# A change to a kernel

A Trainium2 kernel in raw Bass. Each change is traced through the code before it is run; then its result is given, and at the end why.

## The inputs

From the reference program:

~~~python
D_MODEL = 1024
BATCH = 1
SEQ = 2048
DEPTH = 1
DEC_BATCH = 8
DEC_SEQ = 4
PAST_LEN = 16384
PAGE_SIZE = 128
S5_WIDTH = D_MODEL // 2
S5_GROUP = 16
S5_GROUPS = S5_WIDTH // S5_GROUP
S5_STATE = 64
GLA_HEADS = 4
GLA_KEY_WIDTH = D_MODEL // 4
GLA_VAL_WIDTH = D_MODEL // 2
GLA_DK = GLA_KEY_WIDTH // GLA_HEADS
GLA_DV = GLA_VAL_WIDTH // GLA_HEADS
GLA_GATE_RANK = 16
GLA_TAU = 16.0
GLA_CHUNK = 64
D_FF = 4 * D_MODEL
EPS = 1e-6
OFF_U = 0
OFF_Q = OFF_U + S5_WIDTH
OFF_K = OFF_Q + GLA_KEY_WIDTH
OFF_V = OFF_K + GLA_KEY_WIDTH
OFF_R = OFF_V + GLA_VAL_WIDTH
OFF_A = OFF_R + GLA_VAL_WIDTH
OFF_GS = OFF_A + GLA_GATE_RANK
OFF_GG = OFF_GS + D_MODEL
IN_WIDTH = OFF_GG + D_MODEL
kernel_name = "s5_gla_gated_hybrid_step"
_drawn_inputs = setup_inputs
def setup_inputs(seed: int = 0) -> dict:
    key = jax.random.key(seed)
    ks = jax.random.split(key, 32)
    f32 = jnp.float32
    nrm = lambda i, shape, scale: jax.random.normal(ks[i], shape, f32) * scale
    n_idx = jnp.arange(S5_STATE, dtype=f32)[None, :]
    return {
        "x_prompt": nrm(0, (BATCH, SEQ, D_MODEL), 1.0),
        "x_sample": nrm(1, (DEC_BATCH, DEC_SEQ, D_MODEL), 1.0),
        "state_s5_re": nrm(2, (DEC_BATCH, S5_GROUPS, S5_STATE), 1.0),
        "state_s5_im": nrm(3, (DEC_BATCH, S5_GROUPS, S5_STATE), 1.0),
        "state_gla": nrm(4, (DEC_BATCH, GLA_HEADS, GLA_DK, GLA_DV), 0.5),
        "g_mix": 1.0 + nrm(5, (D_MODEL,), 0.02),
        "w_in": nrm(6, (D_MODEL, IN_WIDTH), D_MODEL ** -0.5),
        "lam_re": -0.5 + nrm(7, (S5_GROUPS, S5_STATE), 0.01),
        "lam_im": jnp.pi * n_idx + nrm(8, (S5_GROUPS, S5_STATE), 0.01),
        "log_dt": jax.random.uniform(ks[9], (S5_GROUPS,), f32, math.log(1e-3), math.log(1e-1)),
        "b_re": nrm(10, (S5_GROUPS, S5_STATE, S5_GROUP), (2.0 * S5_GROUP) ** -0.5),
        "b_im": nrm(11, (S5_GROUPS, S5_STATE, S5_GROUP), (2.0 * S5_GROUP) ** -0.5),
        "c_re": nrm(12, (S5_GROUPS, S5_GROUP, S5_STATE), (2.0 * S5_STATE) ** -0.5),
        "c_im": nrm(13, (S5_GROUPS, S5_GROUP, S5_STATE), (2.0 * S5_STATE) ** -0.5),
        "d_skip": nrm(14, (S5_GROUPS, S5_GROUP), 1.0),
        "w_s5_glu": nrm(15, (S5_WIDTH, S5_WIDTH), S5_WIDTH ** -0.5),
        "w_gate_up": nrm(16, (GLA_GATE_RANK, GLA_KEY_WIDTH), GLA_GATE_RANK ** -0.5),
        "b_gate": nrm(17, (GLA_KEY_WIDTH,), 0.01),
        "g_gla_norm": 1.0 + nrm(18, (GLA_DV,), 0.02),
        "w_s5_br": nrm(19, (S5_WIDTH, D_MODEL), S5_WIDTH ** -0.5),
        "w_gla_br": nrm(20, (GLA_VAL_WIDTH, D_MODEL), GLA_VAL_WIDTH ** -0.5),
        "w_out": nrm(21, (D_MODEL, D_MODEL), D_MODEL ** -0.5),
        "g_ffn": 1.0 + nrm(22, (D_MODEL,), 0.02),
        "w_ff1": nrm(23, (D_MODEL, D_FF), D_MODEL ** -0.5),
        "w_ff2": nrm(24, (D_FF, D_MODEL), D_FF ** -0.5),
        "g_final": 1.0 + nrm(25, (D_MODEL,), 0.02),
    }
def setup_inputs(seed=0):
    import zlib
    import numpy as np
    out = dict(_drawn_inputs(seed))
    spreads = {}
    factors = {'lam_re': 4.161, 'b_gate': 8.0, 'g_gla_norm': 8.0, 'g_ffn': 3.249, 'g_final': 2.777}
    for name, (base, spread) in spreads.items():
        noise = np.random.default_rng([zlib.crc32(name.encode()), seed]).standard_normal(out[name].shape)
        drawn = base * np.exp(spread * noise) if base else spread * noise
        out[name] = jnp.asarray(drawn.astype(out[name].dtype))
    for name, factor in factors.items():
        out[name] = (out[name] * factor).astype(out[name].dtype)
    return out
~~~

## The kernel

This version passes the check below. Parts that the changes do not touch are left out, as marked.

~~~python
from contextlib import ExitStack
import concourse.bass as bass
import numpy as np
from concourse import mybir
F32 = mybir.dt.float32
F32R = mybir.dt.float32r
U8 = mybir.dt.uint8
ALU = mybir.AluOpType
ACT = mybir.ActivationFunctionType
P = 128
D_MODEL = 1024
SEQ = 2048
DEC_BATCH, DEC_SEQ = 8, 4
S5_WIDTH, S5_GROUP, S5_GROUPS, S5_STATE = 512, 16, 32, 64
HEADS, DK, DV = 4, 64, 128
# ... lines 16 to 21 left out
DS = DEC_BATCH // HALVES
# ... lines 23 to 26 left out
KT_S = S5_WIDTH // P
WB = 4 * P
RING = 4
RAW = 2
J = 8
PAIRS = S5_GROUPS // 2
NC = TP // J
UC = NC + 2 * DS
YC = NC + DS
EC = NC + 2
C_T, C_PR, C_PI, C_QR, C_QI, C_EC, C_ES = 0, 256, 384, 512, 640, 768, 768 + EC
C_W = 768 + 2 * EC
X_PIECE = 2
CR = 4
C = 128
CHUNKS = TP // C
STEPS = CHUNKS + 1
LEVELS = [64, 32, 16, 8, 4, 2, 1]
NL = len(LEVELS)
DEC_LEVELS = [l for l, s in enumerate(LEVELS) if 2 * s <= DEC_SEQ]
DE_K, DE_Q = NL * 2 * C, (NL + 1) * 2 * C
DE_W = (NL + 2) * 2 * C
IT_A = 0
IT_GLU = IT_A + 6
IT_M1 = IT_GLU + 1
IT_R = IT_M1 + 6
IT_M2 = IT_R + 2
IT_OUT = IT_M2 + 6
IT_FF = IT_OUT + 4
ITERS = IT_FF + 32
FF_GROUPS = D_FF // (4 * P)
GG_ORDER = [2, 3, 4, 5, 6, 7, 0, 1]
JOBS = ([("k", m) for m in range(2)] + [("u", m) for m in range(4)] + [("v", m) for m in range(4)]
        + [("gs", m) for m in range(8)] + [("r", m) for m in range(4)] + [("gg", m) for m in GG_ORDER]
        + [("bg", m) for m in range(5)] + [("glu", m) for m in range(4)] + [("bg", m) for m in range(5, 8)]
        + [("bs", m) for m in range(8)])
JOB = {job: j for j, job in enumerate(JOBS)}
BANK_USES = 3 * len(JOBS) // 2
JOB_AT = {"k": (IT_A * RING + 12, 2, 2), "u": (IT_A * RING, 2, 2), "v": (IT_A * RING + 16, 2, 2),
          "gs": (IT_M1 * RING, 3, 2), "bs": (IT_M1 * RING + 2, 3, 1), "r": (IT_R * RING, 2, 2),
          "gg": (IT_M2 * RING, 3, 2), "bg": (IT_M2 * RING + 2, 3, 1), "glu": (IT_GLU * RING, 1, 1)}
def stored_blocks(job):
    at, step, n = JOB_AT[job[0]]
    return [at + step * job[1] + x for x in range(n)]
LOADS = [IT_A * RING + 8 + x for x in range(4)]
JOB_FIRST = []
for _job in JOBS:
    JOB_FIRST.append(len(LOADS))
    LOADS += stored_blocks(_job)
JOB_FIRST.append(len(LOADS))
LOADS += [IT_OUT * RING + x for x in range(16)]
assert len(LOADS) == IT_FF * RING and sorted(LOADS) == list(range(IT_FF * RING))
HALF_BLOCKS = ITERS * RING
B_JOBS = [("gs", m) for m in range(1, 8)] + [("r", m) for m in range(4)]
B_EACH = 4
C_JOBS = [("gg", m) for m in GG_ORDER[1:]]
def b_block(i):
    return B_JOBS[i // 3], i % 3
def c_blocks(t):
    n = 3 * len(C_JOBS)
    return [(C_JOBS[i // 3], i % 3) for i in range(n * t // PAIRS, n * (t + 1) // PAIRS)]
# ... lines 88 to 93 stand in the diff
A_H, A_H1, A_O, A_Z, A_M = 0, RT, 2 * RT, 3 * RT, 4 * RT
A_G = 5 * RT
A_E, E_W = A_G + 2 * N, 1240
A_END = A_E + E_W
REGIONS = [("h0", A_H, RT), ("h1", A_H1, RT), ("o", A_O, RT), ("z", A_Z, RT), ("m", A_M, RT),
           ("g", A_G, 2 * N), ("e", A_E, E_W)]
X_HI = [A_H, A_Z]
X_LO = [A_H1, A_O]
QKV = [A_Z, A_H1]
WORK = [A_M, A_H]
SIDE = [A_O, A_M]
S_WA, S_WH, S_WL = 0, 1024, 2048
S_LOW, S_GT = 3072, [4112, 0]
S_UP = [5200, 5200 + J * UC]
S_STAGE = [6240, 6240 + N]
S_R3 = 5200
S_DE = [0, DE_W]
S_ATT = 2 * DE_W
S_S0, S_KTM = DE_W, DE_W + 1024
S_Y = 0
S_T, S_W = [4224 + 130 * q for q in range(4)], [4224 + 520 + 130 * q for q in range(2)]
W_R = S5_GROUPS * UC
Q_V = 4 * N
C_SLOT = [C_W * r for r in range(CR)]
E_OS, E_VTS = A_E, A_E + HEADS * DT
E_ST = [A_E + HEADS * DT + 2 * YC * x for x in range(2)]
E_SQ = E_ST[1] + 2 * YC
E_NORM = A_E
E_TH, E_TT, E_SIN, E_SINH, E_COS = (A_E + 144 * x for x in range(5))
E_PRR, E_PIR = A_E + 720, A_E + 848
E_SHIFT = A_E + 976
B_C, B_BB, B_TMP, B_CBD, B_K, B_SKIP = (A_Z + Q_V + x for x in (0, 1024, 1536, 2560, 3584, 2048))
P_STAGE = [A_O, A_Z + Q_V]
T_STAGE = A_M + 4096
ANGLES = 9
SETS = {"q": (1, 1), "gate": (1, 1), "out": (4, 4), "ff": (48, 48)}
SET_BASE, SET_TOTAL = {}, [0, 0]
for _name in SETS:
    SET_BASE[_name] = tuple(SET_TOTAL)
    SET_TOTAL = [a + b for a, b in zip(SET_TOTAL, SETS[_name])]
NORM = [{"x": 0, "ffn": 1, "y": 3}, {"x": 2, "ffn": 4, "y": 5}]
NORM_USED = [{"ffn": 0, "y": 6}, {"ffn": 12}]
SP_X, SP_OG, SP_Z5, SP_O5, SP_MG, SP_H2, SP_ALL = 0, 8, 12, 16, 20, 28, 36
V_MIX, V_FFN, V_FIN, V_BG, V_GLA, V_SEQ = 0, 8, 16, 24, 26, 27
V_ALL = V_SEQ + DS
MAGIC = 12582912.0
PI2_1, PI2_2, PI2_3 = 6.28125, 0.0019350051879882812, 3.019916050e-07
def ff_before(g, part):
    if part == "down":
        return (min(g + 2, FF_GROUPS) if isinstance(g, int) else g + 2), g
    return g, (max(g - 1, 0) if isinstance(g, int) else g - 1)
def ff_set(g, part):
    ups, downs = ff_before(g, part)
    return ups * 2 + downs * 4
def ff_it(g, part):
    ups, downs = ff_before(g, part)
    return ups * 2 + downs * 2
class Arena:
    def __init__(self, tensors):
        self.tensors = tensors
    def find(self, col):
# ... lines 155 to 158 left out
    def __getitem__(self, key):
        rows, span = key
        tensor, start = self.find(span.start)
        return tensor[rows, span.start - start:span.stop - start]
# ... lines 163 to 165 left out
def build(nc, xT, wpack, wa, wgu_d, vec_d, ident_d, masks_d, dmask_d, s5small, b_d, c_d, cbd_d, dcol_d,
          s5dec_d, gladec_d, yT, s5_prompt, gla_prompt, s5_dec_out, gla_dec_out):
    u_dram = nc.dram_tensor("u_scratch", (KT_S, P, J, UC), F32, kind="Internal").ap()
    y_dram = nc.dram_tensor("y_scratch", (KT_S, P, J, YC), F32, kind="Internal").ap()
    c_dram = nc.dram_tensor("s5_constants", (PAIRS, P, C_W), F32, kind="Internal").ap()
    gs_dram = nc.dram_tensor("gate_s5_scratch", (KT_D, P, N), F32, kind="Internal").ap()
    gg_dram = nc.dram_tensor("gate_gla_scratch", (KT_D, P, N), F32, kind="Internal").ap()
    with ExitStack() as ctx:
        slab_at = (nc.sbuf_usable_end - A_END * 4) // 64 * 64
        def regions(kind, dt):
            return Arena([nc.alloc_sbuf_tensor_at(f"{kind}_{name}", [P, width], dt, offset=slab_at + start * 4)
                          for name, start, width in REGIONS])
        fa, ra = regions("f", F32), regions("r", F32R)
        def sb(name, shape, dt=F32):
            return ctx.enter_context(nc.sbuf_tensor(name, shape, dt))
        def sem(name):
            return ctx.enter_context(nc.semaphore(name))
        w_raw = sb("w_raw", [P, RAW, WB])
        w_hi = sb("w_hi", [P, RING, WB], F32R)
        w_lo = sb("w_lo", [P, RING, WB], F32R)
        khT = sb("khT", [P, 256])
        masks = sb("masks", [P, NL * 256 + 512], U8)
        dmask = sb("dmask", [DT, len(DEC_LEVELS) * 32 + 64], U8)
        ident = sb("ident", [P, P])
        ones = sb("ones", [P, P])
        vec = sb("vec", [P, V_ALL])
        wgu = sb("wgu", [RANK, 2 * P])
        dcol = sb("dcol", [P, S5_GROUPS])
        gla_s = sb("gla_s", [P, 2, 2, DV])
        decay = sb("decay", [P, 2, 8])
        s5_carry = sb("s5_carry", [P, 2, PAIRS])
        s5_m8 = sb("s5_m8", [P, PAIRS])
        s5_a4 = sb("s5_a4", [P, 2, PAIRS])
        s5_dec = sb("s5_dec", [P, 2, PAIRS, DS])
        s5_new = sb("s5_new", [P, 2, PAIRS, DS])
        s5_tmp = sb("s5_tmp", [P, 2, PAIRS, DS])
        zero = sb("zero", [P, 1])
        eps = sb("eps", [P, 1])
        sml = sb("s5_small", [P, len(SMALL), PAIRS])
        assert nc.sbuf_base <= slab_at, (nc.sbuf_base, slab_at)
        ps = ctx.enter_context(nc.psum_tensor("ps", [P, 8, 512], F32))
        w_landed = [sem(f"w_landed{s}") for s in range(RAW)]
        w_split = [sem(f"w_split{s}") for s in range(RING)]
        w_used = [sem(f"w_used{s}") for s in range(RING)]
        set_read = [sem("set0_read"), sem("set1_read")]
        dense_done = sem("dense_done")
        dense_read = [sem("dense0_read"), sem("dense1_read")]
        const_landed, s5in_landed, bc_landed, cbd_landed = (sem("const_landed"), sem("s5in_landed"),
                                                            sem("bc_landed"), sem("cbd_landed"))
        masks_landed = sem("masks_landed")
        x_landed = [sem(f"x_landed{n}") for n in range(KT_D // X_PIECE)]
        res_landed, wa_landed = sem("res_landed"), sem("wa_landed")
        ones_ready = sem("ones_ready")
        sq_ready, sq_used, ssum_ready, ms_done = sem("sq_ready"), sem("sq_used"), sem("ssum_ready"), sem("ms_done")
        ms_read, root_ready = sem("ms_read"), sem("root_ready")
        full_ready, hi_ready, split_ready = sem("full_ready"), sem("hi_ready"), sem("split_ready")
        u_pad, u_landed = sem("u_pad"), sem("u_landed")
        u_stored = [sem("u_stored0"), sem("u_stored1")]
        wa_split, low_done, low_ready, gpre_done = sem("wa_split"), sem("low_done"), sem("low_ready"), sem("gpre_done")
        gln_ready, gmin_ready = sem("gln_ready"), sem("gmin_ready")
        dt_ready, trig_in, trig_out = sem("dt_ready"), sem("trig_in"), sem("trig_out")
        q_ready, q_stored, e_ready, e_stored, g_ready = (sem("q_ready"), sem("q_stored"), sem("e_ready"),
                                                         sem("e_stored"), sem("g_ready"))
        tp_done, p_ready, t_ready, tp_stored = sem("tp_done"), sem("p_ready"), sem("t_ready"), sem("tp_stored")
        t_stored = sem("t_stored")
        k_done, k_ready, shift_done = sem("k_done"), sem("k_ready"), sem("shift_done")
        c_landed = [sem(f"c_landed{s}") for s in range(CR)]
        chunk_in_done, chunk_in_read = sem("chunk_in_done"), sem("chunk_in_read")
        state_ready, yrow_done, yrow_read = sem("state_ready"), sem("yrow_done"), sem("yrow_read")
        yrow_stored, yperm_landed, gelu_ready = sem("yrow_stored"), sem("yperm_landed"), sem("gelu_ready")
        s5dec_landed, s5dec_ready, s5dec_stored = sem("s5dec_landed"), sem("s5dec_ready"), sem("s5dec_stored")
        diff_ready, exp_ready, mul_ready = sem("diff_ready"), sem("exp_ready"), sem("mul_ready")
        vt_done, vt_ready, kht_done, kht_ready = sem("vt_done"), sem("vt_ready"), sem("kht_done"), sem("kht_ready")
        level_a_done, level_done, att_ready = sem("level_a_done"), sem("level_done"), sem("att_ready")
        o_done, o_read, sup_done, s_ready = sem("o_done"), sem("o_read"), sem("sup_done"), sem("s_ready")
        s0_landed, ktm_ready, s0_ready, s0_stored = sem("s0_landed"), sem("ktm_ready"), sem("s0_ready"), sem("s0_stored")
        silu_ready, osq_ready, gms_done = sem("silu_ready"), sem("osq_ready"), sem("gms_done")
        gms_read, groot_ready = sem("gms_read"), sem("groot_ready")
        gs_stored = [sem("gs_stored0"), sem("gs_stored1")]
        gg_stored = [sem("gg_stored0"), sem("gg_stored1")]
        gg_landed = [sem(f"gg_landed{m}") for m in range(2, KT_D)]
        gs_landed = [sem(f"gs_landed{m}") for m in range(KT_D)]
        gs_ready = sem("gs_ready")
        hidden_full, hidden_hi, hidden_split = sem("hidden_full"), sem("hidden_hi"), sem("hidden_split")
        y_ready, y_stored, end_stored = sem("y_ready"), sem("y_stored"), sem("end_stored")
        def tile(arena, at, k):
            return arena.at(at + k * N, 0, N)
        def ft(at, k=0):
            return tile(fa, at, k)
        def rt(at, k=0):
            return tile(ra, at, k)
        def hf(at, k=0):
            return tile(ra, at, k).bitcast(F32)
        def fv(at, n):
            return fa[:, at:at + n]
        def cols(tile):
            return [tile[:, 0:352], tile[:, 352:N].rearrange("p (b n) -> p b n", b=2)]
        def psum_cols(s):
            return [ps[:, 3 * s, 0:352], ps[:, 3 * s + 1:3 * s + 3, 0:344]]
        def set_count(half, s, stage, n):
            return half * SET_TOTAL[s] + SET_BASE[stage][s] + n
        def block_bank(job, b):
            return 6 + (3 * JOB[job] + b) % 2
        def block_read(half, job, b):
            n = 3 * JOB[job] + b
            return dense_read[n % 2], half * BANK_USES + n // 2 + 1
        def job_used(half, job):
            last = JOB_FIRST[JOB[job] + 1] - 1
            return w_used[last % RING], half * ITERS + last // RING + 1
        def full_count(half, n):
            return half * (SP_ALL - KT_S - KT_D) + n - (KT_S if n > SP_Z5 else 0)
        def small(name, n=1):
            k = SMALL.index(name)
            return sml[:, k:k + n, :] if n > 1 else sml[:, k, :]
        def rows_of(h):
            return slice(64 * (h % 2), 64 * (h % 2) + 64), h // 2
        def r_tile(half, m):
            return ft(WORK[half] + W_R, m) if m < 3 else ft(SIDE[half] + S_R3)
        def r_tile_lo(half, m):
            return rt(WORK[half] + W_R, m) if m < 3 else rt(SIDE[half] + S_R3)
        def qk_chunk(half, first, c, L):
            at = QKV[half] + first * N
            return fa[:, at:at + 2 * N].rearrange("p (t n) -> p t n", t=2)[:, :, c * C:c * C + L]
        def v_chunk(half, c):
            return E_VTS if c == CHUNKS else QKV[half] + Q_V + c * HEADS * DV
        def o_chunk(half, c):
            return E_OS if c == CHUNKS else QKV[half] + Q_V + c * HEADS * C
        def o_head(half, h):
            at = QKV[half] + Q_V
            return fv(at, CHUNKS * HEADS * C).rearrange("p (c n) -> p c n", c=CHUNKS)[:, :, h * C:(h + 1) * C]
        def by_chunk(tile):
            return tile[:, 0:TP].rearrange("p (c n) -> p c n", c=CHUNKS)
        def two(at, L):
            return fv(at, 2 * L).rearrange("p (t n) -> p t n", t=2)
        def levels(dec):
            return DEC_LEVELS if dec else range(NL)
        def sum_bank(n, b):
            return 3 + b if n == NORM[0]["y"] else 6 + b % 2
        consts = [(vec[:, :], vec_d), (ident[:, :], ident_d), (wgu[:, :], wgu_d), (dcol[:, :], dcol_d)]
        mask_floats = [(fv(A_M, NL * 256 + 512), masks_d),
                       (fa[0:DT, A_M + 4096:A_M + 4096 + dmask.shape[1]], dmask_d)]
# ... lines 307 to 314 stand in the diff
                    sp.dma_start(w_raw[:, g % RAW, :], wpack[LOADS[i]]).then_inc(w_landed[g % RAW], 16)
                with sp.Fori(IT_FF, ITERS) as it:
                    for s in range(RING):
                        sp.wait_ge(w_split[(s - RAW) % RING], half * ITERS + it + (1 if s >= RAW else 0))
                        sp.dma_start(w_raw[:, s % RAW, :], wpack[bass.ds(it * RING + s, 1)].rearrange(
                            "o p n -> p (o n)")).then_inc(w_landed[s % RAW], 16)
        @block.gpsimd
        def _(pool):
            pool.memset(zero[:, :], 0.0)
            pool.drain()
            def split(s, n):
                raw = w_raw[:, s % RAW, :]
                pool.wait_ge(w_landed[s % RAW], (n * (RING // RAW) + s // RAW + 1) * 16)
                if not isinstance(n, int):
                    pool.wait_ge(w_used[s], n)
                pool.tensor_tensor(w_hi[:, s, :], raw, zero[:, :].to_broadcast([P, WB]), ALU.subtract)
                pool.drain()
                pool.tensor_tensor(w_lo[:, s, :], raw, w_hi[:, s, :].bitcast(F32), ALU.subtract
                                   ).then_inc(w_split[s], 1)
            for s in range(RING):
                split(s, 0)
            with pool.Fori(1, HALVES * ITERS) as n:
                for s in range(RING):
                    split(s, n)
        @block.tensor
        def _(pe):
            def set_free(half, s, stage, n):
                pe.wait_ge(set_read[s], set_count(half, s, stage, n))
            def three(out, wh, wl, h, l, first, last):
                pe.matmul(out, wh, h, start=first, stop=False)
                pe.matmul(out, wh, l, start=False, stop=False)
                return pe.matmul(out, wl, h, start=False, stop=last)
            def tiles_of(s, k, total, wh, wl, hi, lo):
                for b, (c0, cn) in enumerate(BLK):
                    ins = three(ps[:, 3 * s + b, 0:cn], wh, wl, hi(k)[:, c0:c0 + cn], lo(k)[:, c0:c0 + cn],
                                k == 0, k == total - 1)
                return ins
            def product(s, blocks, hi, lo):
                for n, (place, it) in enumerate(blocks):
                    pe.wait_ge(w_split[place], it + 1)
                    for q in range(4):
                        last = tiles_of(s, 4 * n + q, 4 * len(blocks), w_hi[:, place, q * P:(q + 1) * P],
                                        w_lo[:, place, q * P:(q + 1) * P], hi, lo)
                    last.then_inc(w_used[place], 1)
            def dense(half, job, b, hi, lo):
                j = JOB[job]
                first, end = JOB_FIRST[j], JOB_FIRST[j + 1]
                c0, cn = BLK[b]
                out = ps[:, block_bank(job, b), 0:cn]
                n = 3 * j + b
                pe.wait_ge(dense_read[n % 2], half * BANK_USES + n // 2)
                for x in range(first, end):
                    place = x % RING
                    if b == 0:
                        pe.wait_ge(w_split[place], half * ITERS + x // RING + 1)
                    for q in range(4):
                        k = 4 * (x - first) + q
                        last = three(out, w_hi[:, place, q * P:(q + 1) * P], w_lo[:, place, q * P:(q + 1) * P],
                                     hi(k)[:, c0:c0 + cn], lo(k)[:, c0:c0 + cn], k == 0, k == 4 * (end - first) - 1)
                    if b == len(BLK) - 1:
                        last.then_inc(w_used[place], 1)
# ... lines 376 to 380 left out
            def row_sums(n, squares):
                pe.wait_ge(ssum_ready, n + 1)
                for b, (c0, cn) in enumerate(BLK):
# ... lines 384 to 409 left out
            def s5_kernel():
# ... lines 411 to 413 left out
                for t in range(PAIRS):
                    out = ps[:, 0, 2 * S5_GROUP * t:2 * S5_GROUP * (t + 1)]
                    pe.matmul(out, fv(G_RE + P * t, P), fv(B_CBD + 2 * S5_GROUP * t, 2 * S5_GROUP), start=True, stop=False)
                    last = pe.matmul(out, fv(G_IM + P * t, P), fv(B_CBD + 512 + 2 * S5_GROUP * t, 2 * S5_GROUP),
# ... lines 418 to 427 left out
            def s5_shifts(js):
                pe.wait_ge(k_ready, 1)
                for j in js:
                    if j >= 4:
                        pe.wait_ge(t_ready, j - 3)
                    w0 = S5_GROUP * (J - 1 - j)
                    pe.matmul(ps[:, j % 4, 0:512], fv(E_SHIFT + w0, P), fv(B_K, 512), start=True, stop=True
                              ).then_inc(shift_done, 1)
            def values(half, m):
# ... lines 437 to 439 left out
                elif half == 0 and m == 0:
                    pe.wait_ge(t_ready, J)
# ... lines 442 to 458 left out
            def gla_levels(half, c):
# ... lines 460 to 462 left out
                for l in levels(dec):
                    for h in (0, 2, 1, 3):
                        rows, t = rows_of(h)
                        col, at = l * 128 + t * (L // 2), de + l * 256 + t * L
                        right = fa[rows, at:at + L].rearrange("p (b two s) -> p b two s", two=2, s=LEVELS[l])[:, :, 1, :]
                        last = pe.matmul(ps[0:L, 2 * (col // 512) + h % 2, col % 512:col % 512 + L // 2],
                                         fa[rows, at:at + L], right, start=True, stop=True)
# ... lines 470 to 473 left out
                for h in (0, 2, 1, 3):
                    rows, t = rows_of(h)
                    last = pe.matmul(ps[0:L, 4 + h % 2, t * L:t * L + L], k[rows, t, :], q[rows, t, :],
                                     start=True, stop=True)
                last.then_inc(level_done, 1)
            def gla_sums(half, c):
# ... lines 480 to 483 left out
                for h in range(HEADS):
                    rows, t = rows_of(h)
                    kk = h * DK
                    last = pe.matmul(ps[rows, 5, 256 + t * DV:256 + (t + 1) * DV], khT[:, kk:kk + DK],
                                     fv(vt + h * DV, DV), start=True, stop=True)
                last.then_inc(sup_done, 1)
            def gla_dec_sums(half):
                pe.wait_ge(ktm_ready, half + 1)
                for s in range(DS):
                    for h in range(HEADS):
                        rows, t = rows_of(h)
                        kk, at = SIDE[half] + S_KTM + s * 256 + h * DK, (s * 2 + t) * DV
                        last = pe.matmul(ps[rows, at // 512, at % 512:at % 512 + DV], fa[0:DT, kk:kk + DK],
                                         fa[0:DT, E_VTS + h * DV:E_VTS + (h + 1) * DV], start=True, stop=True)
                last.then_inc(sup_done, 1)
            def gla_outs(half, c):
# ... lines 500 to 507 left out
                for h in range(HEADS):
                    rows, t = rows_of(h)
# ... lines 510 to 513 left out
                    if dec:
                        pe.matmul(ps[:, bank, o0:o0 + L], vr, att, start=True, stop=False, skip_group_check=True)
                        for s in range(DS):
                            s0, a = SIDE[half] + S_S0 + (s * 2 + t) * DV, s * DEC_SEQ
                            last = pe.matmul(ps[:, bank, o0 + a:o0 + a + DEC_SEQ], fa[rows, s0:s0 + DV],
                                             fa[rows, qq + a:qq + a + DEC_SEQ], start=False, stop=(s == DS - 1),
                                             skip_group_check=True)
                    else:
                        pe.matmul(ps[:, bank, o0:o0 + L], gla_s[rows, c % 2, t, :], fa[rows, qq:qq + L],
# ... lines 523 to 525 left out
            def s5_in(half, t):
                r = t % CR
                pe.wait_ge(c_landed[r], (half * (PAIRS // CR) + t // CR + 1) * 16)
# ... lines 529 to 535 left out
            def s5_rows(half, t):
                pe.wait_ge(state_ready, half * PAIRS + t + 1)
                pe.wait_ge(yrow_read, half * PAIRS + max(t - 1, 0))
                at, st = QKV[half] + C_SLOT[t % CR], E_ST[t % 2]
                for g in range(2):
                    out, rows = ps[:, 2 * (t % 2) + g, 0:YC], slice(64 * g, 64 * g + 64)
                    pe.matmul(out, fv(at + C_T + P * g, P), fv(WORK[half] + (t * 2 + g) * UC, YC), start=True, stop=False)
                    pe.matmul(out, fa[rows, at + C_QR:at + C_QR + P], fa[rows, st:st + YC], start=False, stop=False)
                    last = pe.matmul(out, fa[rows, at + C_QI:at + C_QI + P], fa[rows, st + YC:st + 2 * YC],
# ... lines 545 to 568 left out
            def gate_products(half):
# ... lines 570 to 572 left out
                for t in range(2):
                    s = 1 - t
                    set_free(half, s, "gate", 0)
                    for b, (c0, cn) in enumerate(BLK):
# ... lines 577 to 590 left out
            for half in range(HALVES):
# ... lines 592 to 604 left out
                for m in range(1, KT_S):
                    dense_tile(half, ("u", m), x_hi, x_lo)
                if half == 0:
# ... lines 608 to 617 left out
                    s5_shifts(range(4, J))
# ... lines 619 to 645 left out
                pe.wait_ge(u_landed, (half + 1) * 16 * J)
# ... lines 647 to 664 left out
                for m in range(5):
                    dense_tile(half, ("bg", m), og_hi, og_lo)
                pe.wait_ge(split_ready, half * SP_ALL + SP_Z5 + KT_S)
                for m in range(KT_S):
                    dense_tile(half, ("glu", m), z_hi, z_lo)
                for m in range(5, KT_D):
                    dense_tile(half, ("bg", m), og_hi, og_lo)
                pe.wait_ge(split_ready, half * SP_ALL + SP_O5 + KT_S)
                for m in range(KT_D):
                    dense_tile(half, ("bs", m), z_hi, z_lo)
                pe.wait_ge(yrow_read, (half + 1) * PAIRS)
# ... lines 676 to 700 left out
        def _(act):
# ... lines 702 to 707 left out
            def block_done(half, job, b):
                if b < len(BLK) - 1:
                    act.wait_ge(dense_done, half * 2 * len(JOBS) + 2 * JOB[job] + b + 1)
# ... lines 711 to 723 left out
            def norm_root(n, at):
                for b, (c0, cn) in enumerate(BLK):
# ... lines 726 to 740 left out
            def input_load(half):
                for n, landed in enumerate(x_landed):
# ... lines 743 to 755 left out
            def u_tile(half, m):
                at = SIDE[half] + S_UP[m % 2]
                up = fv(at, J * UC).rearrange("p (j c) -> p j c", j=J)
# ... lines 759 to 761 left out
                for b, (c0, cn) in enumerate(BLK):
                    block_done(half, job, b)
                    pn, src = min(cn, TP - c0), ps[:, block_bank(job, b), 0:cn]
                    last = act.activation(up[:, :, c0 // J:(c0 + pn) // J], src[:, 0:pn].rearrange("p (c j) -> p j c", j=J),
                                          ACT.Copy)
                    if pn < cn:
                        dec = src[:, pn:cn].rearrange("p (q j) -> p j q", j=DEC_SEQ)
                        act.activation(up[:, 0:DEC_SEQ, NC:NC + DS], dec, ACT.Copy)
                        last = act.activation(up[:, DEC_SEQ:J, NC + DS:UC], dec, ACT.Copy)
# ... lines 771 to 788 left out
                act.dma_start(u_dram[m].rearrange("p j c -> p (j c)"), fv(at, J * UC)).then_inc(u_stored[m % 2], 16)
# ... lines 790 to 828 left out
            def s5_kernel_out():
                act.wait_ge(t_ready, J)
# ... lines 831 to 839 left out
            def values_out(half, m):
# ... lines 841 to 844 left out
                rows = fv(at, CHUNKS * HEADS * DV).rearrange("p (a c n) -> p a c n", a=2, c=4)[:, :, :, m * DV:(m + 1) * DV]
                for a in range(2):
                    act.activation(rows[:, a], ps[:, bank + a, :].rearrange("p (c n) -> p c n", c=4), ACT.Copy)
# ... lines 848 to 876 left out
                        act.wait_ge(gs_stored[m % 2], (half * 4 + m // 2) * 16)
                evac_block(half, job, b, ft(stage))
                if b == len(BLK) - 1:
                    tile_read(half, job)
                    act.dma_start(gs_dram[m], ft(stage)).then_inc(gs_stored[m % 2], 16)
            def u_by_chunks(half, j):
                if j == 0:
                    if half == 0:
                        act.wait_ge(tp_stored, 32)
                        act.wait_ge(t_stored, 16)
                    else:
                        act.wait_ge(y_stored, half * 16 * KT_D)
                act.dma_start(fv(WORK[half], S5_GROUPS * UC)[j * 16:(j + 1) * 16, :].rearrange("p (g c) -> p g c", c=UC),
                              u_dram.rearrange("m (g h) j c -> j h (m g) c", h=S5_GROUP)[j]).then_inc(u_landed, 16)
            def keys_out(half, c):
                L, n = DT if c == CHUNKS else C, half * STEPS + c
                act.wait_ge(kht_done, n + 1)
                act.wait_ge(sup_done, n)
                act.activation(khT[0:L, :], ps[0:L, 4, 256:512], ACT.Copy).then_inc(kht_ready, 1)
            def outs_read(half, c):
                L, n = DT if c == CHUNKS else C, half * STEPS + c
                act.wait_ge(o_done, n + 1)
                act.activation(fv(o_chunk(half, c), HEADS * L).rearrange("p (t a n) -> p a t n", t=2, a=2),
                               ps[:, 4:6, 256:256 + 2 * L].rearrange("p a (t n) -> p a t n", t=2), ACT.Copy
                               ).then_inc(o_read, 1)
            def gla(half):
                for c in range(CHUNKS):
                    keys_out(half, c)
                    if c:
                        exps(half, c + 1)
                    u_by_chunks(half, c)
                    b_out(half, B_EACH * c)
                    b_out(half, B_EACH * c + 1)
                    b_out(half, B_EACH * c + 2)
                    outs_read(half, c)
                    b_out(half, B_EACH * c + 3)
                act.wait_ge(o_done, half * STEPS + CHUNKS)
                act.dma_start(fv(SIDE[half] + S_S0, DS * 2 * DV), gladec_d[half]).then_inc(s0_landed, 16)
                keys_out(half, CHUNKS)
                b_out(half, B_EACH * CHUNKS)
                outs_read(half, CHUNKS)
            def load_consts(half, t):
                act.dma_start(fv(QKV[half] + C_SLOT[t % CR], C_W), c_dram[t]).then_inc(c_landed[t % CR], 16)
            def squares(half, h):
                if h >= 2:
                    act.wait_ge(full_ready, full_count(half, SP_OG + h - 1))
                act.activation(by_chunk(ft(A_G, h % 2)), o_head(half, h), ACT.Square).then_inc(osq_ready, 1)
            def gla_gate_out(half, m, b):
                job = ("gg", m)
                if m < 2:
                    if b == 0:
                        act.wait_ge(full_ready, full_count(half, SP_OG + 3 + m))
                    evac_block(half, job, b, ft(A_G, m), ACT.Sigmoid)
                    return
                stage = SIDE[half] + S_STAGE[m % 2]
                if b == 0:
                    if m < 4:
                        act.wait_ge(gs_stored[m % 2], (half + 1) * 4 * 16)
                    else:
                        act.wait_ge(gg_stored[m % 2], (half * 3 + m // 2 - 1) * 16)
                evac_block(half, job, b, ft(stage), ACT.Sigmoid)
# ... lines 938 to 949 stand in the diff
                              ).then_inc(yperm_landed, 16)
            def s5(half):
                act.wait_ge(level_done, (half + 1) * STEPS)
                act.wait_ge(mul_ready, (half + 1) * STEPS)
                for t in range(CR):
                    load_consts(half, t)
                act.drain()
                act.activation(fv(E_SQ, HEADS * DT), fv(E_OS, HEADS * DT), ACT.Square).then_inc(osq_ready, 1)
                squares(half, 0)
                squares(half, 1)
                for b in range(len(BLK)):
                    gla_gate_out(half, GG_ORDER[0], b)
                act.drain()
                for m in range(HEADS):
                    last = act.activation(r_tile(half, m), r_tile(half, m), ACT.Silu)
                last.then_inc(silu_ready, 1)
                act.wait_ge(s0_ready, half + 1)
                act.dma_start(gla_dec_out[half], fv(SIDE[half] + S_S0, DS * 2 * DV)).then_inc(s0_stored, 16)
                for t in range(PAIRS):
                    act.wait_ge(yrow_done, half * PAIRS + t + 1)
                    if t == CR:
                        act.wait_ge(s0_stored, (half + 1) * 16)
                    act.activation(fv(SIDE[half] + S_Y + t * 2 * YC, 2 * YC).rearrange("p (g c) -> p g c", g=2),
                                   ps[:, 2 * (t % 2):2 * (t % 2) + 2, 0:YC], ACT.Copy).then_inc(yrow_read, 1)
                    if t + CR < PAIRS:
                        load_consts(half, t + CR)
# ... lines 976 to 982 stand in the diff
                        gla_gate_out(half, job[1], b)
                    if t == 0:
                        head_log(half, 0, fv(E_SQ, HEADS * DT), ps[:, 5, 0:HEADS * DT])
                        head_root(fv(E_SQ, HEADS * DT))
                    for h in range(HEADS):
                        if t - NORM_SUM[h] in (0, 1):
                            part = t - NORM_SUM[h]
                            head_log(half, 2 * h + part + 1, ft(A_G, h % 2)[:, 512 * part:512 * (part + 1)], ps[:, 5, :])
                            if part:
                                head_root(ft(A_G, h % 2)[:, 0:TP])
                    for h in range(HEADS):
                        if t == OG_HIGH[h]:
                            act.wait_ge(full_ready, full_count(half, SP_OG + HEADS))
                            act.activation(rt(QKV[half] + Q_V, h), r_tile(half, h), ACT.Copy).then_inc(hi_ready, 1)
                act.wait_ge(s5dec_ready, half + 1)
                act.dma_start(s5_dec_out[half], s5_new[:, :, :, :]).then_inc(s5dec_stored, 16)
            def branches(half):
                y_load(half, KT_S - 1)
                act.wait_ge(*job_used(half, ("gg", GG_ORDER[-1])))
                for s in range(2):
                    act.wait_ge(gg_stored[s], (half + 1) * 3 * 16)
                    act.wait_ge(gs_stored[s], (half + 1) * 4 * 16)
                for m in range(2, KT_D):
                    act.dma_start(ft(X_LO[half], m), gg_dram[m]).then_inc(gg_landed[m - 2], 16)
                for m in range(KT_D):
                    act.dma_start(ft(X_HI[half], m), gs_dram[m]).then_inc(gs_landed[m], 16)
                act.wait_ge(yperm_landed, (half + 1) * 16 * KT_S)
                for m in range(KT_S):
                    z = ft(WORK[half], m)
                    yp = fv(SIDE[half] + S_Y + m * J * YC, J * YC).rearrange("p (j c) -> p j c", j=J)
                    act.activation(z[:, 0:TP].rearrange("p (c j) -> p c j", j=J),
                                   yp[:, :, 0:NC].rearrange("p j c -> p c j"), ACT.Gelu_apprx_tanh)
                    act.activation(z[:, TP:N].rearrange("p (q j) -> p q j", j=DEC_SEQ),
                                   yp[:, 0:DEC_SEQ, NC:YC].rearrange("p j c -> p c j"),
                                   ACT.Gelu_apprx_tanh).then_inc(gelu_ready, 1)
                for m in range(KT_S):
                    act.wait_ge(gelu_ready, half * KT_S + m + 1)
                    act.activation(rt(QKV[half], m), ft(WORK[half], m), ACT.Copy).then_inc(hi_ready, 1)
                def gate(m):
                    act.wait_ge(gs_landed[m], (half + 1) * 16)
                    act.activation(ft(X_HI[half], m), ft(X_HI[half], m), ACT.Sigmoid).then_inc(gs_ready, 1)
                for m in range(KT_S):
                    gate(m)
                for m in range(KT_S):
                    if m < 2:
                        act.wait_ge(*block_read(half, ("bg", 1), 1))
                        act.wait_ge(*block_read(half, ("bg", 1), 2))
                    else:
                        act.wait_ge(full_ready, full_count(half, SP_O5 + m - 1))
                    evac_tile(half, ("glu", m), ft(A_G, m % 2), ACT.Sigmoid)
                act.wait_ge(*job_used(half, ("glu", KT_S - 1)))
                high_parts(half, SP_O5, KT_S, WORK[half], QKV[half])
                for m in range(KT_S, KT_D):
                    gate(m)
                for m in range(KT_D):
                    act.wait_ge(full_ready, full_count(half, SP_MG + m + 1))
                    act.activation(rt(WORK[half], m), ft(X_LO[half], m), ACT.Copy).then_inc(hi_ready, 1)
                    act.dma_start(ft(X_HI[half], m), xT[half, :, m * N:(m + 1) * N]).then_inc(res_landed, 16)
            def out_and_ff(half):
                for k in range(KT_D):
                    act.wait_ge(set_read[k % 2], set_count(half, k % 2, "out", k // 2 + 1))
# ... lines 1044 to 1157 left out
        def _(dve):
# ... lines 1159 to 1162 left out
            def block_done(half, job, b):
                if b < len(BLK) - 1:
                    dve.wait_ge(dense_done, half * 2 * len(JOBS) + 2 * JOB[job] + b + 1)
# ... lines 1166 to 1194 left out
            def trig_angles():
# ... lines 1196 to 1201 left out
                for x in range(1, ANGLES):
                    dve.tensor_scalar(angle(x, E_TH), angle(0, E_TH), float(J << (x - 1)), None, ALU.mult)
# ... lines 1204 to 1227 left out
            def trig():
# ... lines 1229 to 1271 left out
                for q, p4 in enumerate(powers(4)):
                    dve.tensor_copy(s5_a4[:, q, :], p4[:, 0, :])
                for k in range(J):
                    for at, src in ((E_PRR, powers(J - 1 - k)[0]), (E_PIR, powers(J - 1 - k)[1])):
                        dve.tensor_copy(fv(at + k * PAIRS, PAIRS), src[:, 0, :])
                dve.drain()
            def s5_tables():
                def g3(at):
                    return fv(at, 256).rearrange("p (t h) -> p t h", t=PAIRS)
                def over_h(a):
                    return a.unsqueeze(2).to_broadcast([P, PAIRS, S5_GROUP])
# ... lines 1283 to 1288 left out
                q_all = fv(A_M, 4096).rearrange("p (t q j h) -> p t q j h", t=PAIRS, q=2, j=J)
                q_re, q_im = q_all[:, :, 0, :, :], q_all[:, :, 1, :, :]
                tmp = fv(A_M + 4096, 2048).rearrange("p (t j h) -> p t j h", t=PAIRS, j=J)
                wide = [P, PAIRS, J, S5_GROUP]
                p_re, p_im = (x.rearrange("p j t -> p t j").unsqueeze(3).to_broadcast(wide) for x in powers(1, J))
# ... lines 1294 to 1324 left out
                for half_t in range(2):
                    t0, n = 8 * half_t, 8
                    part = [P, n, J, S5_GROUP]
                    g_re, g_im = (fv(A_M + 2048 * q + 1024 * half_t, 1024).rearrange("p (t s h) -> p t s h", t=n, s=J)
                                  for q in range(2))
                    tmp = fv(B_TMP, 1024).rearrange("p (t s h) -> p t s h", t=n, s=J)
                    w_re, w_im = (fv(at, J * PAIRS).rearrange("p (s t) -> p t s", s=J)[:, t0:t0 + n, :].unsqueeze(3)
# ... lines 1332 to 1345 left out
            def s5_kernels():
                def by_group(at):
                    return fv(at, 512).rearrange("p (g h) -> p g h", h=S5_GROUP)
                tt(by_group(B_SKIP), ident[:, P - S5_GROUP:P].unsqueeze(1).to_broadcast([P, S5_GROUPS, S5_GROUP]),
                   dcol[:, :].unsqueeze(2).to_broadcast([P, S5_GROUPS, S5_GROUP]), ALU.mult)
# ... lines 1351 to 1354 left out
                for j in range(J):
                    dve.wait_ge(shift_done, j + 1)
                    out = fv(T_STAGE, PAIRS * 256).rearrange("p (g j h) -> p g j h", g=S5_GROUPS, j=J)[:, :, j, :]
                    dve.tensor_copy(out, ps[:, j % 4, 0:512].rearrange("p (g h) -> p g h", h=S5_GROUP)
# ... lines 1359 to 1462 left out
            def s5_pair(half, t):
                T, W = [SIDE[half] + x for x in S_T], [SIDE[half] + x for x in S_W]
                at, st = QKV[half] + C_SLOT[t % CR], E_ST[t % 2]
# ... lines 1466 to 1493 left out
                for q, op in ((0, ALU.subtract), (1, ALU.add)):
                    tt(s5_carry[:, q, t:t + 1], fv(T[2 * q] + NC, 1), fv(T[2 * q + 1] + NC, 1), op)
                    dve.tensor_copy(fv(st + q * YC + NC, DS), s5_dec[:, q, t, :])
                    last = tt(fv(st + q * YC, NC), fv(T[2 * q], NC), fv(T[2 * q + 1], NC), op)
# ... lines 1498 to 1544 left out
            def branches(half):
                def gla_branch(m):
# ... lines 1547 to 1549 left out
                    for b, (c0, cn) in enumerate(BLK):
                        job = ("bg", m)
# ... lines 1552 to 1558 left out
                for m in range(KT_S):
# ... lines 1560 to 1562 left out
                for m in range(KT_S):
# ... lines 1564 to 1566 left out
                for m in range(KT_S):
# ... lines 1568 to 1570 left out
                for m in range(KT_D):
                    dve.wait_ge(gs_ready, half * KT_D + m + 1)
                    x, y = ft(X_HI[half], m), ft(X_LO[half], m)
                    for b, (c0, cn) in enumerate(BLK):
# ... lines 1575 to 1608 left out
            for half in range(HALVES):
# ... lines 1610 to 1627 left out
                for at in S_UP:
                    up = fv(SIDE[half] + at, J * UC).rearrange("p (j c) -> p j c", j=J)
                    dve.memset(up[:, DEC_SEQ:J, NC:NC + DS], 0.0).then_inc(u_pad, 1)
# ... lines 1631 to 1696 left out
SMALL = (["lam_re", "lam_im", "logdt", "dt", "lr", "lrdt", "mag", "ar", "ai", "t0", "t1", "t2", "t3", "fr", "fi"]
         + ["pr"] + ["pr_"] * J + ["pi"] + ["pi_"] * J)
def lay_out(a):
# ... lines 1700 to 1752 left out
    cbd = np.zeros((2, S5_STATE, 2, PAIRS, 2, S5_GROUP), f)
    cc = c.reshape(2, S5_STATE, 2, PAIRS, S5_GROUP)
    for g in range(2):
        cbd[g, :, :, :, g, :] = cc[g]
    dcol = np.tile(a["d_skip"].T, (J, 1))
# ... lines 1758 to 1772 left out
def kernel(**inputs):
# ... lines 1774 to 1786 left out
    sp = got["s5_prompt"].reshape(2, S5_STATE, 2, PAIRS).transpose(2, 3, 0, 1).reshape(2, 1, S5_GROUPS, S5_STATE)
# ... lines 1788 to 1792 left out
    return tuple(np.ascontiguousarray(v) for v in (y_prompt, y_sample, sp[0], sp[1], gp, sd[0], sd[1], gd))
~~~

## The check

Each version is built for the chip and then run in the instruction-level simulator with its race detector on. The run must end, and the outputs must be finite and agree with the reference within bounds. A version can fail by a data race, a semaphore race, a deadlock, NaN or inf, wrong values, a read of memory that it has not written, or a refusal by the build. The simulator fills memory that was never written with NaN and refuses most reads of bytes that still belong to an earlier tile.

## Change 1, to the kernel above

~~~diff
--- before.py
+++ after.py
@@ -88,6 +88,7 @@
 NORM_PARTS = 1 + 2 * HEADS
 SAMPLE_SCALE = 2
 NORM_SUM = [1, 3, 6, 8]
+Y_STORE_AT = [C_JOBS[3], C_JOBS[5], ("bg", 0), ("bg", 2)]
 SQUARES_AT = {5: 2, 7: 3}
 OG_HIGH = [14, 14, 15, 15]
 RT = 8 * N
@@ -307,8 +308,17 @@
         block = ctx.enter_context(nc.Block())
         @block.sync
         def _(sp):
+            def y_store(half, m):
+                sp.wait_ge(yrow_read, half * PAIRS + (m + 1) * CR)
+                rows = fv(SIDE[half] + S_Y + m * J * YC, J * YC)
+                for j in range(J):
+                    sp.dma_start(y_dram[m].rearrange("(g h) j c -> j h g c", h=S5_GROUP)[j],
+                                 rows[j * 16:(j + 1) * 16, :].rearrange("p (g c) -> p g c", c=YC)).then_inc(yrow_stored, 16)
             for half in range(HALVES):
                 for i in range(IT_FF * RING):
+                    for m, job in enumerate(Y_STORE_AT):
+                        if i == JOB_FIRST[JOB[job]]:
+                            y_store(half, m)
                     g = half * HALF_BLOCKS + i
                     if g >= RAW:
                         sp.wait_ge(w_split[(g - RAW) % RING], (g - RAW) // RING + 1)
@@ -938,12 +948,6 @@
                 if b == len(BLK) - 1:
                     tile_read(half, job)
                     act.dma_start(gg_dram[m], ft(stage)).then_inc(gg_stored[m % 2], 16)
-            def y_store(half, m):
-                act.wait_ge(yrow_read, half * PAIRS + (m + 1) * CR)
-                rows = fv(SIDE[half] + S_Y + m * J * YC, J * YC)
-                for j in range(J):
-                    act.dma_start(y_dram[m].rearrange("(g h) j c -> j h g c", h=S5_GROUP)[j],
-                                  rows[j * 16:(j + 1) * 16, :].rearrange("p (g c) -> p g c", c=YC)).then_inc(yrow_stored, 16)
             def y_load(half, m):
                 act.wait_ge(yrow_stored, (half * KT_S + m + 1) * 16 * J)
                 act.dma_start(fv(SIDE[half] + S_Y + m * J * YC, J * YC), y_dram[m].rearrange("p j c -> p (j c)")
@@ -976,7 +980,6 @@
                     if t % CR == CR - 1:
                         if t >= CR:
                             y_load(half, t // CR - 1)
-                        y_store(half, t // CR)
                     if t in SQUARES_AT:
                         squares(half, SQUARES_AT[t])
                     for job, b in c_blocks(t):
~~~

### Trace

1. The hunks, in order.
 - Hunk 1 adds `Y_STORE_AT`, naming `("gg",6)`, `("gg",0)`, `("bg",0)`, `("bg",2)`.
 - Hunk 2 defines `y_store` on the sync queue and calls it inside the weight-load loop at `JOB_FIRST` of those jobs. It touches `yrow_read`, `yrow_stored`, the `S_Y` rows and `y_dram`.
 - Hunk 3 removes `y_store` from the scalar queue.
 - Hunk 4 removes its call at `t % CR == CR - 1`, leaving `y_load(half, t // CR - 1)` there.

2. Hunk 1 names. `GG_ORDER[1:]` is 3,4,5,6,7,0,1, so `C_JOBS[3]` is `("gg",6)` and `C_JOBS[5]` is `("gg",0)`. All four are keys of `JOB`, and `C_JOBS` is defined above. The four trigger positions are increasing and below `IT_FF * RING`, so each store is issued once per half. Closed.

3. Hunk 2, operands. `fv`, `SIDE`, `YC` and `yrow_stored` exist before the block. The DMA is the same plain SBUF to DRAM copy, which the Trainium skill's DMA page allows from the sync engine. Store m reads columns of 8*YC; the scalar engine writes 2*YC per t, so rows t = 4m..4m+3. The wait `yrow_read >= half*16 + (m+1)*4` covers exactly those. The reads are ordered after the writes.

4. Can the new wait on the load queue deadlock the tensor engine? `c_blocks(t)` ends at 21(t+1)//16.
 - t=3 ends at block 5, inside `C_JOBS[1]`; store 0 stands before the loads of `C_JOBS[3]`, whose first block 9 comes at t=7.
 - t=7 ends at 10; store 1 stands before `C_JOBS[5]`, whose first block 15 comes at t=12.
 - t=11 ends at 15, and t=15 at 21; stores 2 and 3 stand before `bg` 0 and 2, used after the pair loop.
 So `yrow_read` 4, 8, 12 and 16 never need a load held behind their own store, on the printed block schedule.

5. Can `y_load` wait for a store the sync queue cannot reach? To issue the load before position p, the queue needs the split of p-3, hence the use of block p-7.
 - At t=7 the scalar engine has evacuated blocks 0..8, so `C_JOBS[0..2]` are used; for p at `C_JOBS[3]`, p-7 precedes all of them except what is already used.
 - At t=11 blocks 0..13 are done; p at `C_JOBS[5]` gives p-7 in `C_JOBS[1]`.
 - At t=15 blocks 0..18 are done; p at `bg` 0 gives p-7 in `C_JOBS[3]`.
 - In `branches` all 21 are done; p at `bg` 2 gives p-7 in `C_JOBS[4]`.
 No cycle shows. Closed.

6. Hunks 3 and 4: what did the old placement order? On the scalar queue at t=7, the sequence was `y_load(0)`, with `act.wait_ge(yrow_stored, (half*KT_S + m + 1)*16*J)` = 128, and only then `y_store(1)`. So at most one store's eight DMAs could be raising `yrow_stored` when a wait was pending. Store 2 likewise followed the wait for 256, and store 3 the wait for 384.

7. Does anything on the sync queue replace that? In half 0:
 - store 0 issues eight DMAs, each +16, after `yrow_read >= 4`; the queue then goes on with `C_JOBS[3]` and `C_JOBS[4]` loads, which wait only on `w_split`;
 - store 1 waits for `yrow_read >= 8`. That value is raised by the t=7 activation, before the scalar queue reaches the wait of `y_load(0)` in the same trip.
 No line waits for `yrow_stored >= 128` on the sync queue. Store 1 may therefore be issued before the scalar engine has passed its wait for 128.

8. Does queue order save it? The Trainium skill's DMA page says completion is not FIFO per issuing engine, and warns that two in-flight DMAs sharing one semaphore can satisfy an earlier wait with the later one's partial increments. So 128 could be made of increments from both stores if the two were in flight together. `y_load(0)` would then read `y_dram[0]`, and overwrite the first `S_Y` slot, perhaps before store 0 finished.

9. Remaining places. Store 2 is released at t=11 before the wait for 256, store 3 at t=15 before the wait for 384; store 3 stands only two loads behind store 2, so those two can be in flight together: there the fault is real. Across halves, half 1's store 0 needs `yrow_read` 20, raised on the scalar queue after `y_load(3)` of half 0 has waited for 512, so that boundary holds. The total of 64 DMAs is unchanged.

10. Forecast. The deadlock suspicions closed. The unordered increments of `yrow_stored` are structural: store 3's release does not follow the wait for 384, and store 2 may then be unfinished. The semaphore race comes first; a data race on `y_dram` or `S_Y` is its consequence.

Verdict before the run: it fails with a semaphore race (chance of passing: 8 in 100).

### Result

The version failed with a semaphore race.

~~~text
SemaphoreRace: SP (I-224) increments semaphore 171:yrow_stored from 384 to 400 and is not ordered after Activation (I-15928)'s wait for it >= 384, which can be met by SP (I-211) (incremented it to 272), SP (I-212) (incremented it to 288), SP (I-213) (incremented it to 304), SP (I-214) (incremented it to 320), SP (I-215) (incremented it to 336), SP (I-216) (incremented it to 352), SP (I-217) (incremented it to 368), SP (I-218) (incremented it to 384) and also by SP (I-212) (incremented it to 288), SP (I-213) (incremented it to 304), SP (I-214) (incremented it to 320), SP (I-215) (incremented it to 336), SP (I-216) (incremented it to 352), SP (I-217) (incremented it to 368), SP (I-218) (incremented it to 384) and this update: on hardware the wait may pass after either.
~~~

## Trying a fix

Steps 7 to 9 found this fault. Activation's wait for 384 is `y_load(half, 2)` in half 0; SP I-211 to I-218 are store 2, and I-224, raising 384 to 400, belongs to store 3. The repair orders each store's increments after the previous store's on the sync queue.

~~~diff
--- before.py
+++ after.py
@@ -310,4 +310,5 @@
         def _(sp):
             def y_store(half, m):
+                sp.wait_ge(yrow_stored, (half * KT_S + m) * 16 * J)
                 sp.wait_ge(yrow_read, half * PAIRS + (m + 1) * CR)
                 rows = fv(SIDE[half] + S_Y + m * J * YC, J * YC)
~~~

Before store m the sync queue now waits for 0, 128, 256 or 384, plus 512 in half 1. A later increment is thus ordered after every increment that an earlier `y_load` counts, so it cannot stand in for one. The new wait needs only DMAs already issued on its own queue and no load behind it, so it adds no cycle. A deadlock or race later in the kernel, hidden until now, remains the risk. Chance of passing: 88 in 100.

The patched version passed the check.

The run confirms that nothing later in the kernel fails the check; the patched version was not run on a chip. The patch cures the fault: the sync queue does not issue store m until the earlier stores have landed. It gives up any overlap between consecutive stores, and the weight loads behind the new wait are held too. The stores stay off the scalar queue. No other printed place needs mending.

## Why change 1 failed

The deciding rule comes from the Trainium skill's DMA page: completion is not FIFO per issuing engine, so DMAs in flight together on one semaphore can pass a wait early. Before the change, `y_store(half, t // CR)` stood behind the wait in `y_load` on the scalar queue, which ordered each store after the previous one. A chip could load `y_dram[2]` before all of it landed (not run).

The trace in hindsight. Step 9 decided it: store 3 stands only two loads behind store 2, so those two can be in flight together; step 8 had given the rule on completion. The worked pair was store 1 against the wait for 128; the run reported the pair that step 9 listed for store 3. The counts recompute: `yrow_read` 4, 8, 12, 16 and 20, block ends 5, 10, 15 and 21, and 64 DMAs over both halves. The patched version ran to the end in the simulator, which bears out steps 4 and 5 for both halves. The data race of step 10 was not separately reported, and the patch removes its cause.

To carry over. When DMAs that share a counting semaphore move to another queue, check whether the old queue's intervening wait was what kept the next group's increments from meeting the earlier group's threshold; if so, make the new queue wait for the earlier group before it issues the next, or order the next group after the reader's wait for the earlier one, or give each group in flight its own semaphore.
